# A change to a kernel

A Trainium2 kernel in raw Bass. Each change is traced through the code before it is run; then its result is given, and at the end why.

## The inputs

From the reference program:

~~~python
D_MODEL = 1024
BATCH = 1
SEQ = 512
DEPTH = 2
DEC_BATCH = 8
DEC_SEQ = 4
PAST_LEN = 1024
PAGE_SIZE = 128
N_A_LAYERS = DEPTH // 2
N_B_LAYERS = DEPTH - N_A_LAYERS
CHUNK = 128
A_WIDTH = 3 * D_MODEL // 4
A_GROUPS = 4
A_GROUP_DIM = A_WIDTH // A_GROUPS
MEM_TOKENS = 256
MEM_HEADS = 4
MEM_HEAD_DIM = 64
MEM_WIDTH = MEM_HEADS * MEM_HEAD_DIM
HEAD_DIM = 64
NSA_HEADS = A_WIDTH // HEAD_DIM
NSA_KV_HEADS = 4
GQA_GROUP = NSA_HEADS // NSA_KV_HEADS
NSA_WIDTH = NSA_HEADS * HEAD_DIM
KV_WIDTH = NSA_KV_HEADS * HEAD_DIM
N_BRANCH = 3
CMP_BLOCK = 32
CMP_STRIDE = 16
CMP_RATIO = CMP_BLOCK // CMP_STRIDE
CMP_HIDDEN = 2 * HEAD_DIM
SEL_BLOCK = 64
SEL_TOPK = 16
WINDOW = 512
SEL_Q_BLOCK = 32
ROPE_THETA = 500000.0
ROPE_DIM = HEAD_DIM // 4
D_FF = 4 * D_MODEL
DEEPNORM_ALPHA = (2.0 * DEPTH) ** 0.25
DEEPNORM_BETA = (8.0 * DEPTH) ** -0.25
LN_EPS = 1e-5
NEG = -1e30
FORCE_BONUS = 1e4
kernel_name = "yoco_gmlp_nsa_memory_decoder_step"
~~~

The reference program's inputs, by name, type and shape:

~~~text
x_prompt: float32 [1, 512, 1024]
x_sample: float32 [8, 4, 1024]
cache_cmp_kv: float32 [80, 128, 2, 4, 64]
cache_slc_kv: float32 [80, 128, 2, 4, 64]
cache_win_kv: float32 [8, 512, 2, 4, 64]
cache_mem_kv: float32 [2, 8, 256, 2, 4, 64]
page_table: int32 [8, 8]
mem_prompt: float32 [1, 256, 1024]
w_in_a: float32 [1, 1024, 1792]
ln_v_g: float32 [1, 768]
ln_v_b: float32 [1, 768]
w_spatial: float32 [1, 4, 128, 128]
b_spatial: float32 [1, 4, 128]
w_out_a: float32 [1, 1024, 1024]
w_in_b: float32 [1, 1024, 1060]
w_out_b: float32 [1, 1024, 1024]
w_kv_shared: float32 [1024, 1536]
cmp_pe: float32 [32, 2, 64]
w_phi1: float32 [32, 2, 64, 128]
w_phi2: float32 [2, 128, 64]
w_mem_kv: float32 [2, 1024, 512]
ln1_g: float32 [2, 1024]
ln1_b: float32 [2, 1024]
ln2_g: float32 [2, 1024]
ln2_b: float32 [2, 1024]
w_up: float32 [2, 1024, 4096]
w_down: float32 [2, 4096, 1024]
~~~

## The kernel

This version passes the check below. Parts that the changes do not touch are left out, as marked.

~~~python
from contextlib import ExitStack
import numpy as np
import concourse.bass as bass
from concourse import mybir
F32 = mybir.dt.float32
F32R = mybir.dt.float32r
I32 = mybir.dt.int32
ACT = mybir.ActivationFunctionType
ALU = mybir.AluOpType
AX = mybir.AxisListType.X
P = 128
D = 1024
KD = D // P
SEQ, NB, DEC = 512, 8, 4
SAMP = NB * DEC
TOK = SEQ + SAMP
HALF = TOK // 2
NQT = SEQ // P
# ... lines 19 to 21 left out
HD = 64
NH, NG, GQ = 12, 4, 3
FF = 4096
MEM = 256
PAST, PAGE = 1024, 128
STRIDE = 16
NSTR = PAST // STRIDE
NCS = NSTR - 1
NCP = SEQ // STRIDE - 1
ROW = 2 * NG * HD
# ... lines 32 to 35 left out
QROWS = NG * GQ * DEC
C_ID, C_ONE, C_CAUS, C_CMP, C_VAL = 0, 128, 256, 768, 896
C_COS, C_SIN, C_NEW, C_WIN = 897, 937, 977, 1037
C_OV, C_SUMR, C_J, C_BD, C_REP, C_K8, C_K16, C_EPS, C_MIX = 1041, 1055, 1103, 1117, 1125, 1157, 1158, 1159, 1160
NCONST = 1160
SLOT = 2048
# ... lines 42 to 74 left out
def weight_slots(w):
# ... lines 76 to 82 left out
    def down(m, half, tile):
        rows = m[half * FF // 2:(half + 1) * FF // 2, tile * P:(tile + 1) * P]
# ... lines 85 to 107 left out
def build(nc, w, o, scratch):
    with ExitStack() as ctx:
        base = [(nc.sbuf_base + 31) // 32 * 32]
        def sb(name, shape, dt=F32, at=None):
            size = int(np.prod(shape[1:])) * 4
            if at is None:
                at = base[0]
                base[0] += (size + 31) // 32 * 32
            addr[name] = at
            return nc.alloc_sbuf_tensor_at(name, shape, dt, offset=at)
        addr = {}
        def sem(name):
            return ctx.enter_context(nc.semaphore(name))
        ps = ctx.enter_context(nc.psum_tensor("ps", [P, 8, 512], F32))
        cst = sb("cst", [P, NCONST])
# ... lines 123 to 126 left out
        w_raw = sb("w_raw", [P, 2, SLOT])
        w_hi = sb("w_hi", [P, 2, SLOT], F32R)
        w_lo = sb("w_lo", [P, 2, SLOT], F32R)
        arena = sb("arena", [P, 2 * 16 * TOK])
        h_hi = sb("h_hi", [P, 16, TOK], F32R, at=addr["arena"])
        h_lo = sb("h_lo", [P, 16, TOK], F32R, at=addr["arena"] + 16 * TOK * 4)
        xalt = sb("xalt", [P, 2 * KD * TOK], F32, at=addr["x_hi"])
        walt = sb("walt", [P, 4 * SLOT], F32, at=addr["w_hi"])
# ... lines 135 to 142 left out
        vc_s = sb("vc_s", [NSTR, NB, NG * HD])
# ... lines 144 to 153 left out
        stat = sb("stat", [P, 64])
        lnbuf = sb("lnbuf", [P, 8 * TOK], F32, at=addr["sum1"])
        assert addr["tmp"] + 2 * TOK * 4 == addr["sum1"] + 8 * TOK * 4
# ... lines 157 to 162 stand in the diff
            return t[:, k * TOK:(k + 1) * TOK]
        def x3(t):
            return t[:, 0:KD * TOK].rearrange("p (k t) -> p k t", k=KD)
        ident = cst[:, C_ID:C_ID + P]
        ones = cst[:, C_ONE:C_ONE + P]
        def region(t, at, *shape, parts=P):
            n = int(np.prod(shape))
            v = t[0:parts, at:at + n]
            names = "abcd"[:len(shape)]
            if len(shape) == 1:
                return v
            return v.rearrange(f"p ({' '.join(names)}) -> p {' '.join(names)}",
                               **{x: s for x, s in zip(names[:-1], shape[:-1])})
# ... lines 176 to 233 left out
        def product(out, terms, inc=None):
            for n, (lhsT, rhs) in enumerate(terms):
                mm = nc.tensor.matmul(out, lhsT, rhs, start=n == 0, stop=n == len(terms) - 1)
            if inc is not None:
                mm.then_inc(inc, 1)
        def split_terms(a_hi, a_lo, b_hi, b_lo):
            return [(a_hi, b_hi), (a_hi, b_lo), (a_lo, b_hi)]
        def feature_tile(pe, par, bank, c0, nk, width, src_hi, src_lo, late=None):
            wv_hi = w_hi[:, par, 0:nk * width].rearrange("p (k c) -> p k c", c=width)
            wv_lo = w_lo[:, par, 0:nk * width].rearrange("p (k c) -> p k c", c=width)
            for half in range(2):
                cols = slice(half * HALF, (half + 1) * HALF)
                for k in range(nk):
                    if late is not None and half == 0 and k == late[0]:
                        pe.wait_ge(h_lo_ready, late[1])
                    terms = split_terms(wv_hi[:, k, c0:c0 + P], wv_lo[:, k, c0:c0 + P],
# ... lines 250 to 268 left out
        def pe_token_slot(pe, s, t0, n_tok_tiles, a_hi, a_lo, width):
# ... lines 270 to 272 left out
            for j in range(n_tok_tiles):
# ... lines 274 to 276 left out
                terms = []
# ... lines 278 to 303 left out
        def act_square(act, src, par, ready, ready_at, ln, step, cols=slice(0, TOK)):
# ... lines 305 to 307 left out
        def pool_sums(pool, src, par, ready, ready_at, ln, step, cols=slice(0, TOK)):
# ... lines 309 to 366 left out
        def half_tile(pe, par, bank, c0, nk, width, src_hi, src_lo, half, midway=None):
# ... lines 368 to 515 left out
        def each(eng, count, body, last_apart, first_apart=False):
# ... lines 517 to 692 left out
        turned = sem("turned")
# ... lines 694 to 752 left out
        def pe_compress_turn(pe, raw, n0, n_str, first_wait, cs=(0, 1)):
# ... lines 754 to 766 left out
        def compress_copy(eng, who, dst, n0, n_str, free_at, cs=(0, 1)):
# ... lines 768 to 782 left out
        def pe_compress_hidden(pe, q, src, wts, n0, n_seq, n_str, cs=(0, 1)):
            for c in cs:
# ... lines 785 to 792 left out
                for s in range(8):
                    nc.tensor.matmul(out, wts[:, s, c, :], src[:, c, s, :], start=s == 0, stop=False,
                                     skip_group_check=True)
                for s in range(8):
                    nxt = src[:, c, s, :].rearrange("p (a n) -> p a n", n=n_str)[:, :, 1:n_str]
                    mm = nc.tensor.matmul(out1, wts[:, 8 + s, c, :], nxt, start=False, stop=s == 7,
                                          skip_group_check=True)
# ... lines 800 to 807 left out
        def pe_compress_out(pe, q, src, n_seq, n_str):
# ... lines 809 to 812 left out
            for h in range(NG):
                e, pr = h % 2, h // 2
                nc.tensor.matmul(ps[HD * e:HD * e + HD, 0, pr * per:(pr + 1) * per], phi2[:, 0, :],
                                 src[:, 0, h * per:(h + 1) * per], start=True, stop=True)
            for b in range(n_seq):
                for h in range(NG):
                    at = h * per + b * n_str
# ... lines 820 to 937 left out
        def act_stage1(act):
# ... lines 939 to 943 left out
            for s in range(W_MEM, W_MEM + 4):
# ... lines 945 to 952 left out
                for j in range(2):
                    t = 2 * s + j
                    act.wait_ge(tile_done, t + 1)
                    nc.scalar.activation(mkv[:, s // 2, j, 256 * (s % 2):256 * (s % 2) + 256],
                                         ps[:, 2 * (t % 2), 0:256], ACT.Copy).then_inc(read_act, 1)
            meet(act, 1)
        def dve_stage1(dve):
            for n in range(14):
                dve.wait_ge(x_turned, n + 1)
                k = 4 * (n % 2)
                bank = ps[:, 4 + n % 4, :]
                if n < 10:
                    m, c = (P, P * (n // 2)) if n < 8 else (SAMP, SEQ)
                    nc.vector.tensor_copy(resid[:, k:k + 4, c:c + m],
                                          bank[:, 0:4 * m].rearrange("p (k m) -> p k m", k=4)).then_inc(x_read, 1)
# ... lines 968 to 976 left out
            for s in range(W_MEM, W_MEM + 5):
                if s >= 2:
                    dve_split(dve, s)
                if s in (W_MEM + 2, W_MEM + 3):
                    k = s - W_MEM - 2
                    dve.wait_ge(x_hi_ready, k + 1)
                    nc.vector.tensor_tensor(x3(x_lo)[:, 4 * k:4 * k + 4, :], resid[:, 4 * k:4 * k + 4, :],
                                            x3(x_hi)[:, 4 * k:4 * k + 4, :].bitcast(F32), ALU.subtract)
            meet(dve, 1)
# ... lines 986 to 994 stand in the diff
            owners = []
            for u in att["items"]:
                owners += ["act", "dve", "act", "dve"] if u["block"] else ["dve" if u["pos"] == u["tiles"] - 1 else "act"]
# ... lines 998 to 1004 stand in the diff
            return att["pt"][:, at:at + j["n"] * j["tiles"]].rearrange("p (c x) -> p c x", x=P * j["tiles"])
        def pe_att(pe, att, sm):
            items, jobs = att["items"], att["jobs"]
            done = 0
            for n in range(len(items) + SUM_LAG):
                if n < len(items):
                    u = items[n]
                    if u["group"] is not None:
# ... lines 1013 to 1019 stand in the diff
                        for i in range(NQT):
                            for r in range(GQ):
                                at = 32 * (GQ * i + r)
# ... lines 1023 to 1025 left out
                    else:
                        for x, (lhsT, rhs) in enumerate(u["terms"]):
                            mm = nc.tensor.matmul(ps[:, bank, 0:u["n"]], lhsT, rhs, start=x == 0,
                                                  stop=x == len(u["terms"]) - 1)
                    mm.then_inc(sm["scored"], 1)
# ... lines 1031 to 1037 stand in the diff
                                wait_copied(pe, att, sm, ev + i - 2)
                            for r in range(GQ):
                                at = 32 * (GQ * i + r)
                                mm = nc.tensor.transpose(ps[0:32, 6 + (ev + i) % 2, r * P:(r + 1) * P],
                                                         att["pc"][:, at:at + 32], ident)
                            mm.then_inc(sm["turned"], 1)
                    else:
                        if ev >= 2:
                            wait_copied(pe, att, sm, ev - 2)
                        for c in range(0, u["n"], P):
                            mm = nc.tensor.transpose(ps[:, 6 + ev % 2, c:c + P], att["p"][:, v % 5, c:c + P], ident)
                        mm.then_inc(sm["turned"], 1)
                while done < len(jobs) and jobs[done]["due"] == n - SUM_LAG:
# ... lines 1051 to 1057 stand in the diff
                    else:
                        for t in range(j["tiles"]):
                            wait_copied(pe, att, sm, events_before(att, j["due"] - t))
                        pt = pt_place(att, done)
                        chunks = j["n"] // P
# ... lines 1063 to 1065 left out
                    mm.then_inc(sm["summed"], 1)
                    done += 1
        def att_copy(eng, who, att, sm, v):
            u, ev = att["items"][v], events_before(att, v)
# ... lines 1070 to 1084 stand in the diff
                    nc.scalar.activation(dst, src, ACT.Copy).then_inc(sm["pt_act"], 1)
                else:
                    nc.vector.tensor_copy(dst, src).then_inc(sm["pt_dve"], 1)
        def act_att(act, att, sm, before):
            items, outs, done = att["items"], att["outs"], 0
            for n in range(len(items) + SUM_LAG + 1):
                before(act, n)
                v = n - TURN_LAG - 1
                if 0 <= v < len(items):
# ... lines 1094 to 1111 stand in the diff
                    done += 1
        def dve_att(dve, att, sm, before):
            def chained(ins):
                c = dve_chain(ins)
                dve.wait_ge(dve_step, c)
            items, outs, done = att["items"], att["outs"], 0
            for n in range(len(items) + SUM_LAG + 2):
                before(dve, n)
                v = n - TURN_LAG - 1
                if 0 <= v < len(items) and items[v]["block"]:
                    att_copy(dve, "dve", att, sm, v)
# ... lines 1123 to 1131 stand in the diff
                        chained(nc.vector.tensor_reduce(cst_sum, pc3, AX, ALU.add))
                        chained(nc.vector.reciprocal(cst_sum, cst_sum))
                        nc.vector.tensor_tensor(cst_w.rearrange("p (i r) -> p i r", r=GQ),
                                                cst_sum.rearrange("p (i r) -> p i r", r=GQ), u["gate"],
                                                ALU.mult).then_inc(sm["weight"], 1)
                    else:
# ... lines 1138 to 1150 stand in the diff
                                                          strided(cst[:, C_CMP + 32 * i:C_CMP + 32 * i + 1], (0, GQ), (1, 32)),
                                                          ALU.add)
                        chained(ins)
                        chained(nc.vector.tensor_reduce(att["pc_st"][:, 0:12], pc3, AX, ALU.max))
                        nc.vector.tensor_tensor(pc3, pc3, strided(att["pc_st"][:, 0:1], (1, 12), (0, 32)),
                                                ALU.subtract).then_inc(sm["max_ready"], 1)
                    elif u["mask"] is None:
                        sc = ps[:, 2 + n % 4, 0:u["n"]]
                        chained(nc.vector.reduce_max(stat[:, r:r + 1], sc, AX))
                        nc.vector.tensor_scalar(stat[:, 4 + r:5 + r], stat[:, r:r + 1], -SCALE, None,
                                                ALU.mult).then_inc(sm["max_ready"], 1)
                    else:
                        sc = ps[:, 2 + n % 4, 0:u["n"]]
                        nc.vector.tensor_tensor_reduce(sc, sc, u["mask"], -SCALE, -3 * NEG, ALU.add, ALU.min,
                                                       stat[:, 4 + r:5 + r]).then_inc(sm["max_ready"], 1)
                v = n - TURN_LAG - 1
                if 0 <= v < len(items) and not items[v]["block"]:
# ... lines 1168 to 1181 stand in the diff
                                            ALU.mult).then_inc(sm["normed"], 1)
                else:
                    pr = att["p"][:, n % 5, 0:u["n"]]
# ... lines 1185 to 1189 left out
                    ins.then_inc(sm["normed"], 1)
        def no_prep(eng, n):
            return
        def act_samples(act, k0):
            nc.scalar.activation(x3(x_hi)[:, k0:KD, SEQ:TOK], o_s[:, k0:KD, :], ACT.Copy).then_inc(samples_hi, 1)
        def dve_samples(dve, k0, times):
            dve.wait_ge(samples_hi, times)
            nc.vector.tensor_tensor(x3(x_lo)[:, k0:KD, SEQ:TOK], o_s[:, k0:KD, :],
                                    x3(x_hi)[:, k0:KD, SEQ:TOK].bitcast(F32), ALU.subtract)
        def mem_sems(name):
            return {k: sem(f"{name}_{k}") for k in
                    ("k_in0", "k_in1", "v_in", "q_ready", "turned", "kt_ready", "scored", "max_ready", "exp_done", "normed",
                     "p_turned", "pt_ready", "summed", "merged")}
        def pool_mem_key(pool, l, M, sm, b):
            kv = w["cache_mem_kv"][l].rearrange("b (p s) c h d -> b p s (c h d)", s=2)
            if b >= 2:
                pool.wait_ge(sm["turned"], M["past"]["turned"] + b - 1)
# ... lines 1207 to 1252 left out
                mm = nc.tensor.transpose(ps[:, 7, 8 * x:8 * x + 8], M["sums"][:, x * P:(x + 1) * P], ident[0:8, 0:8])
# ... lines 1254 to 1267 left out
        def dve_mem(dve, M, sm):
# ... lines 1269 to 1277 left out
            nc.vector.tensor_scalar(stat[:, 17:18], stat[:, 16:17], -SCALE, None, ALU.mult).then_inc(sm["max_ready"], 1)
# ... lines 1279 to 1285 left out
            nc.vector.tensor_copy(M["sums"][:, 8 * P:16 * P].rearrange("p (b c) -> p b c", b=2),
                                  ps[0:8, 2:4, :]).then_inc(sm["normed"], 1)
            dve.wait_ge(sm["p_turned"], M["past"]["p_turned"] + 2)
# ... lines 1289 to 1313 left out
        ws = region(arena, 15232, 4, P)
        wst = region(arena, 15744, 4, P)
# ... lines 1316 to 1322 stand in the diff
        def group_parts(n):
            g = 2 * (n // 3)
            return [[(g, slice(0, P))], [(g, slice(0, HD)), (g + 1, slice(HD, P))], [(g + 1, slice(0, P))]][n % 3]
        def mem_att(qt, kt, rows):
            items, jobs, outs = [], [], []
# ... lines 1328 to 1342 left out
        def att_a():
            items, jobs, outs = mem_att(qm_a, km_a, mkv[:, 0, :, :])
# ... lines 1345 to 1348 left out
        att_first = att_a()
# ... lines 1350 to 1545 left out
        v_bank = region(arena, 6400, 5, 2, 256)
# ... lines 1547 to 1605 left out
        def pe_kv_first(pe):
            def place(p):
# ... lines 1608 to 1611 left out
            def normed(p0, half, midway=None):
# ... lines 1613 to 1655 left out
        def act_stage3(act):
# ... lines 1657 to 1671 left out
            for c in range(5):
                if c < 4:
                    act_split(act, W_INB + c + 1)
                for j in range(5):
                    t = T_INB + 5 * c + j
                    act.wait_ge(tile_done, t + 1)
                    if c < 3:
                        for first, n in Q_RUNS[c]:
                            to, at = q_place(first), 64 * (first - 4 * c)
# ... lines 1681 to 1694 left out
        def dve_stage3(dve):
# ... lines 1696 to 1708 left out
            for g in range(NG):
                e, pr = g % 2, g // 2
# ... lines 1711 to 1714 left out
        def pool_stage3(pool):
            nc.gpsimd.memset(q_bd[:, :, :, :], 0.0).then_inc(q_bd_clear, 1)
            names = ("cmp", "slc", "win")
            for c in range(6):
                br, kv = c // 2, c % 2
                if kv == 0:
                    pool.wait_ge(roped, br + 1)
# ... lines 1722 to 1724 left out
                done = kv_out[c] if c < 2 else outputs
                pool.dma_start(o[names[br] + "_p"].rearrange("(j p) v x -> v p j x", p=P)[kv], src[:, 0:4, :]).then_inc(done, 16)
                if br < 2:
                    dst = o[names[br] + "_s"][:, kv, :]
                    pool.dma_start(dst, src[0:SAMP, NQT, :]).then_inc(done, 16)
                else:
                    for b in range(NB):
                        pool.dma_start(o["win_s"][b, 512 - DEC:512, kv, :], src[DEC * b:DEC * b + DEC, NQT, :]).then_inc(outputs, 16)
            pool.wait_ge(gates_ready, 1)
            pool.dma_start(scratch, gm[0:SAMP, NQT, 0:36]).then_inc(gates_out, 16)
# ... lines 1735 to 1740 left out
        MB = {"v": region(xalt, 0, NB, 2, 256), "k": region(xalt, 4096, 2, 2, 256), "kt": region(xalt, 5120, 2, 2, MEM),
              "q": region(xalt, 6144, 2, NB, P), "p": region(xalt, 8192, 256), "pt": region(xalt, 8448, 2, P), "qt": qm_b,
              "sums": region(xalt, 4096, 16 * P, parts=8),
# ... lines 1744 to 1750 stand in the diff
        cmp_p_in = sem("cmp_p_in")
        small = {}
        at = 4096
        for name, parts, dims in (("pc", QROWS, (NB, 64)), ("pct", 64, (NB, QROWS)), ("pgt", 64, (NB, QROWS)),
                                  ("imp", QROWS, (NB, 14)), ("eq", QROWS, (NB, 14)), ("bias", QROWS, (NB, 16)), ("bx", QROWS, (P,)),
                                  ("snew", QROWS, (2, NB, DEC)), ("mx", QROWS, (NB, 2, 3)), ("st", QROWS, (4, NB))):
# ... lines 1757 to 1759 left out
        c_scored, c_centred, c_exp, c_normed = (sem(f"c_{x}") for x in ("scored", "centred", "exp", "normed"))
        c_turned, c_copied, c_gated, c_imp, c_imp_read, c_imp2, c_done = (
            sem(f"c_{x}") for x in ("turned", "copied", "gated", "imp", "imp_read", "imp2", "done"))
        slc_in = [sem("slc_in_0"), sem("slc_in_1"), sem("slc_in_2")]
        s_turned, s_read_a, s_read_d, s_scored, s_max, s_exp, s_normed, s_summed, s_moved, s_sum_turned, s_out = (
            sem(f"s_{x}") for x in ("turned", "read_act", "read_dve", "scored", "max", "exp", "normed",
                                    "summed", "moved", "sum_turned", "out"))
        slc_places = [w_raw[:, :, :].rearrange("p a c -> p (a c)"), xalt[:, 0:4096], xalt[:, 4096:8192]]
        slc = [x.rearrange("p (s x) -> p s x", s=8) for x in slc_places]
        win = [region(arena, 0, 4, 512), region(arena, 2048, 4, 512), region(lnbuf, 0, 4, 512)]
        kts = region(walt, 0, 2, 1024)
        ktw = region(walt, 2048, 2, 512)
# ... lines 1772 to 1782 stand in the diff
        ptc = region(lnbuf, 2560, NQT, GQ * P, parts=32)
        def nsa_att(items, jobs, outs):
            tile_jobs = len(jobs)
            for g in range(NG):
                e, pr = g % 2, g // 2
# ... lines 1788 to 1817 left out
        def att_b():
            items, jobs, outs = nsa_att(*mem_att(qm_b, km_b, mkv_b))
            return {"items": items, "jobs": jobs, "outs": outs, "p": region(lnbuf, 0, 5, 512), "pt": region(walt, 0, 3 * 1536),
                    "pc": region(arena, 16960, 384), "pc_st": region(arena, 17344, 36), "ptc": ptc}
        att_second = att_b()
        k_hi_ready, k_lo_ready, q_hi_ready, kc_hi_ready = (sem(x) for x in ("k_hi_ready", "k_lo_ready", "q_hi_ready", "kc_hi_ready"))
        def first_item(g):
            return 16 + 25 * g
        def prep_at(n):
            return next((g for g in range(NG) if n == (2 if g == 0 else first_item(g - 1) + 8)), None)
        def q_part(g):
            e, pr = g % 2, g // 2
            return q_t[HD * e:HD * e + HD, GQ * pr:GQ * pr + GQ, 0:SEQ]
        def k_part(g):
            e, pr = g % 2, g // 2
# ... lines 1833 to 1837 left out
        def act_prep(act, n):
            if n == 0:
                for e in range(2):
                    half = slice(HD * e, HD * e + HD)
                    ins = nc.scalar.activation(strided(kcs[half, e, 0, 0:1], (128, 2), (1, 32)), kc_p[half, :, :], ACT.Copy)
                ins.then_inc(kc_hi_ready, 1)
            g = prep_at(n)
# ... lines 1845 to 1853 stand in the diff
            if n == 0:
                dve.wait_ge(kc_hi_ready, 1)
# ... lines 1856 to 1870 left out
            nc.vector.tensor_tensor(ks[g % 2][own(g), :, 1, :], k_part(g), ks[g % 2][own(g), :, 0, :].bitcast(F32),
                                    ALU.subtract).then_inc(k_lo_ready, 1)
            dve.wait_ge(q_hi_ready, g + 1)
            nc.vector.tensor_tensor(qs[g % 2][other(g), :, :], q_part(g), qs[g % 2][own(g), :, :].bitcast(F32),
                                    ALU.subtract).then_inc(q_lo_ready, 1)
        def sp_prep(sp):
            for g in range(NG):
# ... lines 1878 to 1884 stand in the diff
            pool_mem_first(pool, 1, MB, mem_b)
            pool_mem_rest(pool, 1, MB, mem_b)
            src = o["cmp_p"].rearrange("(n s) v x -> n (s v x)", s=STRIDE)
            pool.dma_start(walt[0:32, 0:STRIDE * ROW], src).then_inc(cmp_p_in, 16)
            load_phi1(pool, phi1_b, phi1_b_in)
            slc_load(0)
            pool.wait_ge(turned, 80)
            pool.dma_start(mkv_b[:, :, :], o["mem_kv"][1].rearrange("(j p) x -> p j x", p=P)).then_inc(mkv_b_in, 16)
            pool.wait_ge(blocks, 5)
            pool.wait_ge(mem_b["merged"], 2)
            for b in range(NB):
                if b >= 3:
                    pool.wait_ge(s_summed, b - 2)
                if b >= 1:
# ... lines 1899 to 1904 stand in the diff
        def pe_stage4(pe):
            pe_mem(pe, MB, mem_b)
# ... lines 1907 to 1913 left out
            pe.wait_ge(mem_b["merged"], 2)
# ... lines 1915 to 1945 left out
            nc.tensor.matmul(ps[0:QROWS, 3, 0:14 * NB], cst[0:QROWS, C_SUMR:C_SUMR + QROWS],
                             small["imp"].rearrange("p b j -> p (b j)"), start=True, stop=True).then_inc(c_imp2, 1)
            def turn_keys(b):
# ... lines 1949 to 1951 left out
                for x in range(6):
                    n = s_group(b, x)
                    bank_wait(n)
                    for s in range(4):
                        src = slc[b % 3][:, 4 * (x % 2) + s, :] if x < 4 else win[b % 3][:, s, :]
                        pr = x // 2 if x < 4 else x - 4
                        mm = nc.tensor.transpose(ps[:, 4 + n % 3, s * P:(s + 1) * P], src[:, pr * P:(pr + 1) * P], ident)
                    mm.then_inc(s_turned, 1)
            def bank_wait(n):
# ... lines 1961 to 1966 stand in the diff
                pe.wait_ge(s_read_a, s_group(b, 4) // 2 + 1)
                pe.wait_ge(s_read_d, s_group(b, 5) // 2 + 1)
# ... lines 1969 to 1972 left out
            def turn_probs(b):
# ... lines 1974 to 1979 left out
                mm.then_inc(s_turned, 1)
# ... lines 1981 to 1984 left out
                for br in range(2):
                    mm = nc.tensor.transpose(ps[0:SAMP, 4 + (n + 1) % 3, QROWS * (4 + br):QROWS * (5 + br)],
                                             p_new[:, br, :], ident[0:QROWS, 0:QROWS])
                mm.then_inc(s_turned, 1)
# ... lines 1989 to 2008 stand in the diff
            for b in range(NB):
                score(b)
# ... lines 2011 to 2023 left out
        def s_group(b, x):
            if x < 6:
                return max(8 * b - 2, 0) + x
# ... lines 2027 to 2050 stand in the diff
        def act_stage4(act):
            act_mem(act, MB, mem_b)
            compress_copy(act, "act", xc_b, 64, 32, None)
            act_compress_gelu(act, 4, gel_b, P)
            act.wait_ge(c_centred, 1)
            nc.scalar.activation(small["pc"][:, :, 0:NCS], small["pc"][:, :, 0:NCS], ACT.Exp, scale=SCALE).then_inc(c_exp, 1)
            def move_sums(b):
# ... lines 2058 to 2066 stand in the diff
                nc.scalar.activation(p_win, ps[0:QROWS, 2, :], ACT.Exp, bias=nm[:, 1:2], scale=SCALE, accum_out=sm[:, 1:2])
                nc.scalar.activation(small["snew"][:, 1, b, :], small["snew"][:, 1, b, :], ACT.Exp,
                                     bias=nm[:, 1:2], scale=SCALE, accum_out=sm[:, 3:4]).then_inc(s_exp, 1)
# ... lines 2070 to 2076 left out
                if b >= 1:
                    move_sums(b - 1)
# ... lines 2079 to 2088 stand in the diff
        def bcast(ap, n):
            return strided(ap[:, 0:1], (ap.ap[1][0], NB), (0, n))
        def dve_stage4(dve):
# ... lines 2092 to 2106 left out
            nc.vector.tensor_tensor(live, sc, bcast(st[:, 0, :], NCS), ALU.subtract).then_inc(c_centred, 1)
# ... lines 2108 to 2118 left out
            nc.vector.tensor_tensor(live, live, bcast(st[:, 2, :], NCS), ALU.mult).then_inc(c_normed, 1)
# ... lines 2120 to 2123 left out
            nc.vector.tensor_tensor(live, live, bcast(gs[:, :, 0], NCS), ALU.mult).then_inc(c_gated, 1)
# ... lines 2125 to 2127 left out
            nc.vector.tensor_copy(small["pgt"][0:NCS, :, :], ps[0:NCS, 5, 0:NB * QROWS].rearrange("p (b m) -> p b m", b=NB)
                                  ).then_inc(c_copied, 1)
# ... lines 2130 to 2133 left out
            chained(nc.vector.tensor_tensor(eq, imp2, bcast(st[:, 3, :], 14), ALU.is_equal))
            chained(nc.vector.tensor_tensor(eq, eq, j3, ALU.mult))
            chained(nc.vector.tensor_reduce(st[:, 0, :], eq, AX, ALU.max))
# ... lines 2137 to 2142 stand in the diff
                copied = dve_chain(nc.vector.tensor_copy(bx.rearrange("p (j i) -> p j i", j=16),
                                                         strided(small["bias"][:, b, 0:1], (1, 16), (0, 8))))
                if b >= 1:
                    nc.vector.memset(p_new[:, :, DEC * (b - 1):DEC * b], 0.0)
                dve.wait_ge(s_scored, 2 * b + 1)
                edge = strided(ps[0:QROWS, 2, 0:1], (P, 4))
                chained(nc.vector.tensor_tensor(edge, edge, cst[0:QROWS, C_WIN:C_WIN + 4], ALU.add))
# ... lines 2150 to 2155 stand in the diff
                    sc = ps[0:QROWS, x, :].rearrange("p (s i) -> p s i", s=4)
                    ins = nc.vector.tensor_tensor_reduce(sc, sc, strided(bx[:, 0:1], (0, 4), (1, P)), 1.0,
# ... lines 2158 to 2177 left out
            dve.wait_ge(s_sum_turned, NB)
            for g in range(NG):
                e, pr = g % 2, g // 2
# ... lines 2181 to 2225 left out
        def _(sp):
# ... lines 2227 to 2244 left out
        def _(pool):
# ... lines 2246 to 2257 left out
        def _(pe):
# ... lines 2259 to 2269 left out
        def _(act):
# ... lines 2271 to 2282 left out
        def _(dve):
# ... lines 2284 to 2322 left out
~~~

## The check

Each version is built for the chip and then run in the instruction-level simulator with its race detector on. The run must end, and the outputs must be finite and agree with the reference within bounds. A version can fail by a data race, a semaphore race, a deadlock, NaN or inf, wrong values, a read of memory that it has not written, or a refusal by the build. The simulator fills memory that was never written with NaN and refuses most reads of bytes that still belong to an earlier tile. The race detector takes semaphore waits and drains, with what follows from them, as order. Queue order serves between TensorE's matmuls and transposes, except in the row-tile case below; on another engine it does not order a compute instruction's write after an earlier compute instruction's read, whatever the distance. It also counts as data races, when nothing orders them, two engines on one PSUM bank and 32-partition quadrant, reads included; two matmuls from different row tiles of one tiling mode into one bank and quadrant; and two Pool instructions in which different Q7 cores both read or both write the same 16 partitions, the cores being counted from each operand's start partition. A wait on an engine's compute instruction covers its earlier compute instructions. Most reads of SBUF or PSUM bytes last written under another tensor's name are refused, padding included.

## Change 1, to the kernel above

~~~diff
--- before.py
+++ after.py
@@ -157,6 +157,10 @@
         qs = [sb("qs0", [P, GQ, SEQ], F32R, at=addr["arena"]), sb("qs1", [P, GQ, SEQ], F32R, at=addr["arena"] + 4 * 3584)]
         ks = [sb("ks0", [P, 2, 2, SEQ], F32R, at=addr["arena"] + 4 * 1536),
               sb("ks1", [P, 2, 2, SEQ], F32R, at=addr["walt"] + 4 * 6144)]
+        slc_r = [sb("slc_r0", [P, 4096], F32R, at=addr["w_raw"]), sb("slc_r1", [P, 4096], F32R, at=addr["xalt"]),
+                 sb("slc_r2", [P, 4096], F32R, at=addr["xalt"] + 4 * 4096)]
+        win_r = [sb("win_r0", [P, 2048], F32R, at=addr["arena"] + 4 * 0), sb("win_r1", [P, 2048], F32R, at=addr["arena"] + 4 * 2048), sb("win_r2", [P, 2048], F32R, at=addr["lnbuf"] + 4 * 0)]
+        pt_r = sb("pt_r", [P, 12 * 112], F32R, at=addr["lnbuf"] + 4 * 2048)
         kcs = sb("kcs", [P, NG, 2, 32], F32R, at=addr["lnbuf"] + 4 * 4096)
         assert base[0] <= nc.sbuf_usable_end, base[0]
         def x_tile(t, k):
@@ -986,9 +990,18 @@
         def strided(start, *dims):
             return bass.AP(start.tensor, start.offset, [list(start.ap[0])] + [list(d) for d in dims])
         TURN_LAG, SUM_LAG = 4, 6
-        def att_sems(name):
-            return {k: sem(f"{name}_{k}") for k in
-                    ("scored", "max_ready", "exp_done", "weight", "normed", "turned", "pt_act", "pt_dve", "summed", "hi", "lo")}
+        ATT_SIGNALS = ("scored", "max_ready", "exp_done", "weight", "normed", "turned", "pt_act", "pt_dve", "summed", "hi", "lo")
+        att_sem = {k: sem(f"att_{k}") for k in ATT_SIGNALS}
+        def att_sems(past):
+            return {**att_sem, "past": past}
+        def after(sm, k, n):
+            return sm[k], sm["past"][k] + n
+        def att_totals(att):
+            n, events = len(att["items"]), events_before(att, len(att["items"]))
+            owners = [event_reader(att, ev)[0] for ev in range(events)]
+            return {**{k: n for k in ("scored", "max_ready", "exp_done", "weight", "normed")}, "turned": events,
+                    "pt_act": owners.count("act"), "pt_dve": owners.count("dve"), "summed": len(att["jobs"]),
+                    "hi": len(att["outs"]), "lo": len(att["outs"])}
         def events_before(att, n):
             return sum(4 if u["block"] else 1 for u in att["items"][:n])
         def event_reader(att, ev):
@@ -998,7 +1011,7 @@
             return owners[ev], owners[:ev + 1].count(owners[ev])
         def wait_copied(eng, att, sm, ev):
             who, v = event_reader(att, ev)
-            eng.wait_ge(sm["pt_act"] if who == "act" else sm["pt_dve"], v)
+            eng.wait_ge(*after(sm, "pt_act" if who == "act" else "pt_dve", v))
         def pt_place(att, job, parts=P):
             j = att["jobs"][job]
             at = 1536 * (j["slot"] % 3)
@@ -1013,7 +1026,7 @@
                         pe.wait_ge(q_lo_ready, u["group"] + 1)
                         pe.wait_ge(dup_in[u["group"] % 2], 16 * (u["group"] // 2 + 1))
                     if n >= 4:
-                        pe.wait_ge(sm["exp_done"], n - 3)
+                        pe.wait_ge(*after(sm, "exp_done", n - 3))
                     bank = 2 + n % 4
                     if u["block"]:
                         pe.wait_ge(kc_ready, 1)
@@ -1031,7 +1044,7 @@
                 v = n - TURN_LAG
                 if 0 <= v < len(items):
                     u, ev = items[v], events_before(att, v)
-                    pe.wait_ge(sm["normed"], v + 1)
+                    pe.wait_ge(*after(sm, "normed", v + 1))
                     if u["block"]:
                         for i in range(NQT):
                             if ev + i >= 2:
@@ -1051,7 +1064,7 @@
                     j = jobs[done]
                     out = ps[HD * j["e"]:HD * j["e"] + HD, j["out"] % 2, 0:P * j["tiles"]]
                     if j["first"] and j["out"] >= 2:
-                        pe.wait_ge(sm["lo"], j["out"] - 1)
+                        pe.wait_ge(*after(sm, "lo", j["out"] - 1))
                     if j["block"] is not None:
                         wait_copied(pe, att, sm, j["block"])
                         mm = nc.tensor.matmul(out, j["v"](0), j["src"], start=True, stop=False)
@@ -1070,15 +1083,15 @@
             for i in range(NQT if u["block"] else 1):
                 if event_reader(att, ev + i)[0] != who:
                     continue
-                eng.wait_ge(sm["turned"], ev + i + 1)
+                eng.wait_ge(*after(sm, "turned", ev + i + 1))
                 bank = ps[:, 6 + (ev + i) % 2, :]
                 if u["block"]:
                     if u["free_at"]:
-                        eng.wait_ge(sm["summed"], u["free_at"] + 3 * i)
+                        eng.wait_ge(*after(sm, "summed", u["free_at"] + 3 * i))
                     dst, src = att["ptc"][:, i, :], bank[0:32, 0:GQ * P]
                 else:
                     if u["free_at"]:
-                        eng.wait_ge(sm["summed"], u["free_at"])
+                        eng.wait_ge(*after(sm, "summed", u["free_at"]))
                     dst = pt_place(att, u["job"])[:, :, u["pos"] * P:(u["pos"] + 1) * P]
                     src = bank[:, 0:u["n"]].rearrange("p (c x) -> p c x", x=P)
                 if who == "act":
@@ -1094,18 +1107,18 @@
                     att_copy(act, "act", att, sm, v)
                 if n < len(items):
                     u, r = items[n], n % 4
-                    act.wait_ge(sm["max_ready"], n + 1)
+                    act.wait_ge(*after(sm, "max_ready", n + 1))
                     if u["block"]:
                         nc.scalar.activation(att["pc"], att["pc"], ACT.Exp, scale=SCALE).then_inc(sm["exp_done"], 1)
                     else:
                         if n >= 5:
-                            act.wait_ge(sm["turned"], events_before(att, n - 4))
+                            act.wait_ge(*after(sm, "turned", events_before(att, n - 4)))
                         nc.scalar.activation(att["p"][:, n % 5, 0:u["n"]], ps[:, 2 + n % 4, 0:u["n"]], ACT.Exp,
                                              bias=stat[:, 4 + r:5 + r], scale=SCALE if u["mask"] is None else -1.0,
                                              accum_out=stat[:, 8 + r:9 + r]).then_inc(sm["exp_done"], 1)
                 while done < len(outs) and outs[done]["due"] == n - SUM_LAG - 1:
                     x = outs[done]
-                    act.wait_ge(sm["summed"], x["jobs"])
+                    act.wait_ge(*after(sm, "summed", x["jobs"]))
                     src = ps[HD * x["e"]:HD * x["e"] + HD, done % 2, 0:x["cols"]]
                     nc.scalar.activation(x["hi"], src.rearrange("p (a t) -> p a t", a=x["hi"].shape[1]),
                                          ACT.Copy).then_inc(sm["hi"], 1)
@@ -1123,9 +1136,9 @@
                 v = n - 2
                 if 0 <= v < len(items):
                     u, r = items[v], v % 4
-                    dve.wait_ge(sm["exp_done"], v + 1)
+                    dve.wait_ge(*after(sm, "exp_done", v + 1))
                     if v >= 4:
-                        dve.wait_ge(sm["normed"], v - 3)
+                        dve.wait_ge(*after(sm, "normed", v - 3))
                     if u["block"]:
                         pc3 = att["pc"].rearrange("p (a n) -> p a n", n=32)
                         cst_sum, cst_w = att["pc_st"][:, 12:24], att["pc_st"][:, 24:36]
@@ -1138,13 +1151,13 @@
                         nc.vector.reciprocal(stat[:, 12 + r:13 + r], stat[:, 8 + r:9 + r]).then_inc(sm["weight"], 1)
                 if n < len(items):
                     u, r = items[n], n % 4
-                    dve.wait_ge(sm["scored"], n + 1)
+                    dve.wait_ge(*after(sm, "scored", n + 1))
                     if n >= 4:
-                        dve.wait_ge(sm["exp_done"], n - 3)
+                        dve.wait_ge(*after(sm, "exp_done", n - 3))
                     if u["block"]:
                         pc3 = att["pc"].rearrange("p (a n) -> p a n", n=32)
                         if u["turned"]:
-                            dve.wait_ge(sm["turned"], u["turned"])
+                            dve.wait_ge(*after(sm, "turned", u["turned"]))
                         for i in range(NQT):
                             ins = nc.vector.tensor_tensor(pc3[:, GQ * i:GQ * i + GQ, :],
                                                           ps[:, 2 + n % 4, 96 * i:96 * i + 96].rearrange("p (a n) -> p a n", n=32),
@@ -1168,14 +1181,14 @@
                     att_copy(dve, "dve", att, sm, v)
                 while done < len(outs) and outs[done]["due"] == n - SUM_LAG - 2:
                     x = outs[done]
-                    dve.wait_ge(sm["hi"], done + 1)
+                    dve.wait_ge(*after(sm, "hi", done + 1))
                     src = ps[HD * x["e"]:HD * x["e"] + HD, done % 2, 0:x["cols"]]
                     nc.vector.tensor_tensor(x["lo"], src.rearrange("p (a t) -> p a t", a=x["hi"].shape[1]),
                                             x["hi"].bitcast(F32), ALU.subtract).then_inc(sm["lo"], 1)
                     done += 1
         def pool_att(pool, att, sm):
             for n, u in enumerate(att["items"]):
-                pool.wait_ge(sm["weight"], n + 1)
+                pool.wait_ge(*after(sm, "weight", n + 1))
                 if u["block"]:
                     pc3 = att["pc"].rearrange("p (a n) -> p a n", n=32)
                     nc.gpsimd.tensor_tensor(pc3, pc3, strided(att["pc_st"][:, 24:25], (1, 12), (0, 32)),
@@ -1316,7 +1329,7 @@
         bsp = region(arena, 16256, 4, P)
         wbd = region(arena, 16768, 4, SAMP, parts=SAMP)
         km_a = region(arena, 16896, 2, MEM)
-        mem_a, ua, samples_hi = mem_sems("mem"), att_sems("ua"), sem("samples_hi")
+        mem_a, ua, samples_hi = mem_sems("mem"), att_sems({k: 0 for k in ATT_SIGNALS}), sem("samples_hi")
         MA = {"v": region(arena, 7616, NB, 2, 256), "k": region(arena, 0, 2, 2, 256), "kt": region(arena, 1024, 2, 2, MEM),
               "q": region(arena, 2048, 2, NB, P), "p": region(arena, 4096, 256), "pt": region(arena, 4352, 2, P), "qt": qm_a,
               "sums": region(arena, 0, 16 * P, parts=8), "past": {k: 0 for k in mem_a}}
@@ -1744,7 +1757,7 @@
               "past": {"k_in0": 16 * NB // 2, "k_in1": 16 * NB // 2, "v_in": 16 * NB, "q_ready": 2, "turned": NB, "kt_ready": NB,
                        "scored": NB, "max_ready": 1, "exp_done": 2, "normed": 2, "p_turned": 2, "pt_ready": 1, "summed": 1,
                        "merged": 1}}
-        mem_b, ub = mem_a, att_sems("ub")
+        mem_b, ub = mem_a, att_sems(att_totals(att_first))
         phi1_b = region(arena, 0, 16, 2, P)
         xc_b = region(arena, 4096, 2, 8, P)
         gel_b = region(arena, 6144, 2, P)
@@ -1772,11 +1785,14 @@
         p_sel = region(walt, 3072, 1024, parts=QROWS)
         p_win = region(walt, 4096, 512, parts=QROWS)
         p_new = region(walt, 4608, 2, SAMP, parts=QROWS)
-        pt_s = region(walt, 4672, 12, QROWS)
+        pt_s = pt_r[:, :].rearrange("p (s m) -> p s m", m=112)
+        P_LO = 64
+        s_pt_hi, s_pt_lo, s_v_hi, s_v_lo_slc, s_v_lo_win = (
+            sem(f"s_{x}") for x in ("pt_hi", "pt_lo", "v_hi", "v_lo_slc", "v_lo_win"))
         pt_n = region(walt, 5248, 2, QROWS, parts=SAMP)
         mkv_b = region(walt, 6144, 2, 512)
         km_b = region(walt, 7168, 2, MEM)
-        sums_s = region(walt, 5376, 2, 256, parts=24)
+        sums_s = region(walt, 5376, 2, 256, parts=112)
         mkv_b_in = sem("mkv_b_in")
         km_b_turned = sem("km_b_turned")
         km_b_read = sem("km_b_read")
@@ -1845,9 +1861,9 @@
             if g is None:
                 return
             if g == 1:
-                act.wait_ge(ub["summed"], 4)
+                act.wait_ge(*after(ub, "summed", 4))
             if g >= 2:
-                act.wait_ge(ub["scored"], first_item(g - 1))
+                act.wait_ge(*after(ub, "scored", first_item(g - 1)))
             nc.scalar.activation(ks[g % 2][own(g), :, 0, :], k_part(g), ACT.Copy).then_inc(k_hi_ready, 1)
             nc.scalar.activation(qs[g % 2][own(g), :, :], q_part(g), ACT.Copy).then_inc(q_hi_ready, 1)
         def dve_prep(dve, n):
@@ -1878,7 +1894,18 @@
                 sp.wait_ge(k_lo_ready, g + 1)
                 sp.dma_start(ks[g % 2][other(g), :, :, :].bitcast(F32), ks[g % 2][own(g), :, :, :].bitcast(F32)).then_inc(dup_in[g % 2], 16)
         slc_rows = w["cache_slc_kv"].rearrange("n (a s) c h d -> (n a) (s c h d)", s=8)
+        def v_parts(place, rows, n):
+            raw, split = (x.rearrange("p (s x) -> p s x", s=n) for x in (place, rows[:, :]))
+            return raw[:, :, 256:512], split[:, :, 0:256], split[:, :, 256:512]
+        def slc_v(b):
+            return v_parts(slc_places[b % 3], slc_r[b % 3], 8)
+        def win_v(b):
+            return v_parts(win[b % 3].rearrange("p s x -> p (s x)"), win_r[b % 3], 4)
         def pool_stage4(pool):
+            def v_low(b):
+                pool.wait_ge(s_v_hi, 2 * b + 2)
+                raw, hi, lo = slc_v(b)
+                nc.gpsimd.tensor_tensor(lo, raw, hi.bitcast(F32), ALU.subtract).then_inc(s_v_lo_slc, 1)
             def slc_load(b):
                 nc.gpsimd.indirect_dma_start(slc_places[b % 3], None, slc_rows,
                                              bass.IndirectOffsetOnAxis(rows_s[:, b:b + 1], 0)).then_inc(slc_in[b % 3], 16)
@@ -1899,6 +1926,11 @@
                     slc_load(b)
                 pool.dma_start(win[b % 3], w["cache_win_kv"][b].rearrange("(p s) c h d -> p s (c h d)", s=4)
                                ).then_inc(slc_in[b % 3], 16)
+                if b == 2:
+                    v_low(0)
+                if b >= 2:
+                    v_low(b - 1)
+            v_low(NB - 1)
             meet(pool, 4)
             pool_att(pool, att_second, ub)
             meet(pool, 5)
@@ -1961,6 +1993,9 @@
                 if n >= 3:
                     reader, v = s_reader(n - 3)
                     pe.wait_ge(s_read_a if reader == "act" else s_read_d, v)
+                    probs = [b for b in range(NB) if s_group(b, 6) == n - 3]
+                    if probs:
+                        pe.wait_ge(s_pt_lo, probs[0] + 1)
             def score(b):
                 if b >= 1:
                     pe.wait_ge(s_exp, 2 * b)
@@ -1989,20 +2024,27 @@
             def values(b):
                 pe.wait_ge(s_read_a, s_group(b, 6) // 2 + 1)
                 pe.wait_ge(s_read_d, s_group(b, 7) // 2 + 1)
-                for pr in range(2):
-                    c, vc = 24 * pr, slice(256 + P * pr, 256 + P * pr + P)
-                    terms = [(pt_s[:, s, c:c + 24], slc[b % 3][:, s, vc]) for s in range(8)]
-                    terms += [(pt_s[:, 8 + s, c:c + 24], win[b % 3][:, s, vc]) for s in range(4)]
-                    terms += [(small["pgt"][0:NCS, b, c:c + 24], vc_s[0:NCS, b, P * pr:P * pr + P])]
-                    terms += [(pt_n[:, br, c:c + 24], v_bank[0:SAMP, NQT, br, P * pr:P * pr + P]) for br in range(2)]
-                    at = 256 * (b % 2) + P * pr
-                    product(ps[0:24, 7, at:at + P], terms, s_summed if pr else None)
+                pe.wait_ge(s_v_lo_slc, b + 1)
+                pe.wait_ge(s_v_lo_win, b + 1)
+                at = 256 * (b % 2)
+                (_, s_hi, s_lo), (_, w_hi_, w_lo_) = slc_v(b), win_v(b)
+                chunks = [(hi[:, x, :], lo[:, x, :]) for hi, lo, n in ((s_hi, s_lo, 8), (w_hi_, w_lo_, 4)) for x in range(n)]
+                for c, parts in enumerate(chunks):
+                    for x, v in enumerate(parts):
+                        nc.tensor.matmul(ps[0:112, 7, at:at + 256], pt_s[:, c, :], v, start=c == 0 and x == 0, stop=False,
+                                         skip_group_check=True)
+                terms = [(small["pgt"][0:NCS, b, :], vc_s[0:NCS, b, :])]
+                terms += [(pt_n[:, br, :], v_bank[0:SAMP, NQT, br, :]) for br in range(2)]
+                for x, (p, v) in enumerate(terms):
+                    mm = nc.tensor.matmul(ps[0:QROWS, 7, at:at + 256], p, v, start=False, stop=x == 2, skip_group_check=True)
+                mm.then_inc(s_summed, 1)
             def turn_sums(b):
                 pe.wait_ge(s_moved, b + 1)
                 for pr in range(2):
                     c = QROWS * b + 24 * pr
-                    mm = nc.tensor.transpose(ps[:, 3, c:c + 24], sums_s[:, b % 2, P * pr:P * pr + P], ident[0:24, 0:24])
-                mm.then_inc(s_sum_turned, 1)
+                    product(ps[:, 3, c:c + 24], [(sums_s[r:r + QROWS, b % 2, P * pr:P * pr + P],
+                                                  cst[r:r + QROWS, C_ID + r + 24 * pr:C_ID + r + 24 * pr + 24])
+                                                 for r in (0, P_LO)], s_sum_turned if pr else None)
             pe.wait_ge(c_copied, 2)
             turn_keys(0)
             pe.wait_ge(c_done, 1)
@@ -2027,24 +2069,37 @@
             return 8 * b + x + (6 if b < NB - 1 else 0)
         def s_reader(n):
             return ("act", n // 2 + 1) if n % 2 == 0 else ("dve", n // 2 + 1)
+        def probs_copy(eng, who, b, x, bank):
+            chunks, n = (slice(0, 8), 8) if x == 6 else (slice(8, 12), 4)
+            hi, lo = pt_s[:, chunks, 0:QROWS], pt_s[:, chunks, P_LO:P_LO + QROWS]
+            src = bank[:, 0:n * QROWS].rearrange("p (s m) -> p s m", m=QROWS)
+            if who == "act":
+                ins = nc.scalar.activation(hi, src, ACT.Copy)
+                ins.then_inc(s_read_a if x == 6 else s_pt_hi, 1)
+                return
+            if x == 6:
+                eng.wait_ge(s_read_a, s_group(b, 6) // 2 + 1)
+                nc.vector.tensor_tensor(lo, src, hi.bitcast(F32), ALU.subtract).then_inc(s_pt_lo, 1)
+            else:
+                eng.wait_ge(s_pt_hi, b + 1)
+                nc.vector.tensor_copy(pt_n[:, :, :], bank[0:SAMP, 4 * QROWS:6 * QROWS].rearrange("p (s m) -> p s m", m=QROWS))
+                nc.vector.tensor_tensor(lo, src, hi.bitcast(F32), ALU.subtract).then_inc(s_read_d, 1)
         def s_copy(eng, who, b, xs):
             for x in xs:
                 if b == NB:
                     return
                 n = s_group(b, x)
-                if s_reader(n)[0] != who:
+                if x < 6 and s_reader(n)[0] != who:
                     continue
                 eng.wait_ge(s_turned, n + 1)
                 bank = ps[:, 4 + n % 3, :]
+                if x >= 6:
+                    probs_copy(eng, who, b, x, bank)
+                    continue
                 if x < 4:
                     moves = [(kts[:, x // 2, 512 * (x % 2):512 * (x % 2) + 512], bank)]
-                elif x < 6:
+                else:
                     moves = [(ktw[:, x - 4, :], bank)]
-                elif x == 6:
-                    moves = [(pt_s[:, 0:8, :], bank[:, 0:8 * QROWS].rearrange("p (s m) -> p s m", m=QROWS))]
-                else:
-                    moves = [(pt_s[:, 8:12, :], bank[:, 0:4 * QROWS].rearrange("p (s m) -> p s m", m=QROWS)),
-                             (pt_n[:, :, :], bank[0:SAMP, 4 * QROWS:6 * QROWS].rearrange("p (s m) -> p s m", m=QROWS))]
                 for dst, src in moves:
                     ins = nc.scalar.activation(dst, src, ACT.Copy) if who == "act" else nc.vector.tensor_copy(dst, src)
                 ins.then_inc(s_read_a if who == "act" else s_read_d, 1)
@@ -2058,9 +2113,16 @@
                 act.wait_ge(s_summed, b + 1)
                 if b >= 2:
                     act.wait_ge(s_sum_turned, b - 1)
-                nc.scalar.activation(sums_s[:, b % 2, :], ps[0:24, 7, 256 * (b % 2):256 * (b % 2) + 256],
+                nc.scalar.activation(sums_s[:, b % 2, :], ps[0:112, 7, 256 * (b % 2):256 * (b % 2) + 256],
                                      ACT.Copy).then_inc(s_moved, 1)
+            def v_high(b):
+                if b == NB:
+                    return
+                act.wait_ge(s_turned, s_group(b, 5) + 1)
+                for raw, hi, _ in (win_v(b), slc_v(b)):
+                    nc.scalar.activation(hi, raw, ACT.Copy).then_inc(s_v_hi, 1)
             s_copy(act, "act", 0, range(6))
+            v_high(0)
             for b in range(NB):
                 act.wait_ge(s_max, 2 * b + 1)
                 nm, sm = stat[0:QROWS, 38:40], stat[0:QROWS, 40:44]
@@ -2079,10 +2141,11 @@
                 s_copy(act, "act", b + 1, range(1, 3))
                 s_copy(act, "act", b + 1, range(3, 6))
                 s_copy(act, "act", b, range(6, 8))
+                v_high(b + 1)
             move_sums(NB - 1)
             meet(act, 4)
             act_att(act, att_second, ub, act_prep)
-            act.wait_ge(ub["summed"], len(att_second["jobs"]))
+            act.wait_ge(*after(ub, "summed", len(att_second["jobs"])))
             act_split(act, W_OUTB)
             act_samples(act, 0)
             meet(act, 5)
@@ -2137,6 +2200,7 @@
             chained(nc.vector.tensor_tensor(eq, j3, bcast(st[:, 0, :], 14), ALU.is_equal))
             nc.vector.tensor_scalar(small["bias"][:, :, 1:15], eq, NEG, None, ALU.mult).then_inc(c_done, 1)
             dve.wait_ge(c_done, 1)
+            nc.vector.memset(pt_s[:, :, QROWS:P_LO].bitcast(F32), 0.0)
             s_copy(dve, "dve", 0, range(6))
             for b in range(NB):
                 bx = small["bx"]
@@ -2150,6 +2214,9 @@
                 chained(nc.vector.reduce_max(mx[:, b, 1, 0:1], ps[0:QROWS, 2, :], AX))
                 chained(nc.vector.tensor_reduce(stat[0:QROWS, 37:38], mx[:, b, 1, :], AX, ALU.max))
                 nc.vector.tensor_scalar(stat[0:QROWS, 39:40], stat[0:QROWS, 37:38], -SCALE, None, ALU.mult).then_inc(s_max, 1)
+                dve.wait_ge(s_v_hi, 2 * b + 1)
+                raw, hi, lo = win_v(b)
+                nc.vector.tensor_tensor(lo, raw, hi.bitcast(F32), ALU.subtract).then_inc(s_v_lo_win, 1)
                 dve.wait_ge(s_scored, 2 * b + 2)
                 dve.wait_ge(dve_step, copied)
                 for x in range(2):
~~~

### Trace

1. The hunks, in order.
 - Aliases: `slc_r` (F32R over `w_raw` and `xalt`), `win_r` (over arena and lnbuf), `pt_r` (lnbuf words 2048 to 3392).
 - Attention semaphores: one shared set `att_sem` with a `past` offset through `after`. The printed att waits are rewritten, `ua` has past 0, and `ub` has past `att_totals(att_first)`.
 - `pt_s` moves to `pt_r` as 12 chunks of 112 columns, `sums_s` grows to 112 partitions, and five semaphores are new.
 - `slc_v`/`win_v` views; Pool `v_low`; Act `v_high`; DVE window low part and memset.
 - `bank_wait` gains `s_pt_lo`; `values` becomes hi/lo products into `ps[0:112, 7, ...]`.
 - `turn_sums` turns two transposes into two-term products into bank 3.
 - `probs_copy` splits groups 6 and 7; `move_sums` moves 112 rows.

2. Space and names. lnbuf holds 8*544 = 4352 words. `win_r2` takes 0..2048, `pt_r` takes 12*112 = 1344 words to 3392, and `kcs` takes 4096..4352, so these three are disjoint. `ptc` at 2560 belongs to `act_att` and `dve_att`, which Act reaches after `meet(act, 4)`. Every column of `pt_s` has a writer under that name: 0:48 hi, 48:64 the memset, 64:112 lo. `sums_s` covers walt 5376..5888; `pt_n` ends at 5344 and `mkv_b` starts at 6144. No overlap shows in the printed regions.

3. Shared attention semaphores. Could an old `ua` increment meet a `ub` wait? `ub` waits start at the totals of `att_first`, so they need every `ua` increment plus new ones. For example, `scored` for item 0 needs n_a + 1. `turned` counts 4 events per block item, and `pt_act`/`pt_dve` are counted from `event_reader`, the same function that picks the copier. The `hi` and `lo` totals are one per out, matching one increment per out. The offsets agree. The stage barriers that separate the two uses are mostly left out.

4. Value split, order of access. Does the hi write destroy keys still needed? `v_high(b)` waits `s_turned >= s_group(b, 5) + 1`, and PE transposes groups 0 to 5 of `b` in order, so the wait covers all key reads; hi goes to columns 0:256, the key half. Window hi then slc hi each increment `s_v_hi`: 2b+1 after the window, 2b+2 after slc. DVE waits `2 * b + 1` before the window low part, and Pool waits `2 * b + 2` in `v_low`. The low part overwrites raw in place, element for element. The raw read uses the name the load wrote; the later matmul reads use `slc_r`/`win_r`, the names Act, Pool and DVE wrote.

5. Pool progress. At b=2 Pool does load 2, `v_low(0)`, `v_low(1)`. `v_low(1)` needs `s_v_hi >= 4`, given at the end of Act's b=0 trip, which needs keys 1 turned; load 1 was already issued. At b=3 Pool waits `s_summed >= 1`, which is `values(0)`, and that needs `s_v_lo_slc >= 1` from `v_low(0)`, already done. Then `v_low(2)` runs. A middle trip b=5 waits `s_summed >= 3`, needing `v_low(2)`, done at b=3. `v_low(7)` follows the loop. No cycle is visible.

6. Probability copies. Group 6 of b=0 is n = 12, even: Act writes hi and increments `s_read_a`. DVE waits `s_read_a >= 7` before reading the same bank, so no two readers share it. Group 7 is n = 13: Act increments `s_pt_hi`, DVE waits for it, then increments `s_read_d`, as `s_reader(13)` expects. For n = 15, which reuses n = 12's bank, `bank_wait` adds `s_pt_lo >= 1`, covering DVE's read. For b=7, group 6 is n = 62, also even, so the parity holds.

7. `values`. The first chunk starts with `start=True` on `ps[0:112, 7, at:at + 256]`, 256 columns inside one bank, and 23 more matmuls accumulate. The three extra terms write rows 0:48 with `start=False`, and their bits are already set. Contractions are 128, 63 and 32 partitions, all starting at partition 0. Rows 64:112 hold the product of the low probabilities. The start for the next `b` clears bits over the whole bank, but the previous group is complete and its data stays. This closes.

8. `turn_sums`. Is its accumulation ordered? The code for each `pr` is `product(ps[:, 3, c:c + 24], [... for r in (0, P_LO)], ...)`.
 - First matmul, r = 0: lhsT `sums_s[0:48, b % 2, ...]`, rhs `cst[0:48, ...]`. Contraction is 48 partitions from 0, output `ps[:, 3, 0:24]`.
 - Second matmul, r = 64: lhsT `sums_s[64:112, ...]`, rhs `cst[64:112, C_ID + 64 ...]`. Contraction is 48 partitions from 64, same output, `start=False`.

 A contraction of 48 rows fits a 64-row tile, and the Trainium skill's TensorE page says the row tile follows the start partition of `lhsT`/`rhs`. So the first sits in row tile 0 and the second in row tile 64 of one mode, each 128 columns wide since the output has 128 partitions.

9. What stands between these two? `product` issues `nc.tensor.matmul` in a plain loop and attaches an increment only to the last one; no `pe.wait_ge` falls between the terms. The single wait in `turn_sums` is `s_moved`, ahead of both. The check counts two matmuls from different row tiles of one tiling mode into one bank and quadrant as a race, and queue order does not serve across row tiles. The Trainium skill's PSUM page agrees: different row tiles cannot access one bank at the same time, software must synchronise them, and the pair was measured raising the collision error. Here both write all four quadrants of bank 3, the same 24 columns, and the second adds onto the first. The removed code used one transpose with 24 partitions from 0 per `pr`, so it had no second row tile.

10. Could the pair be read as one full-array tile? The second begins at partition 64, so it cannot be a 128-row tile. At 48 rows the first needs only 64. The pr = 1 pair repeats the conflict at columns 24:48. Every `b` does it, beginning with `turn_sums(0)`.

11. Remaining places. `ks` waits through `after(ub, ...)` keep their old meaning with the offset. `ident[0:24, 0:24]` gives way to identity slices on the diagonal, so values would be the sum of hi and lo rows. The WAR on `pt_s` between `values(b)` and the next hi copy depends on PE's loop order in left-out lines and is not judged.

12. Weighing. Offsets, splits, names and Pool progress close on printed lines. The two-row-tile accumulation in `turn_sums` is unordered on every schedule, and nothing found is met before it. The forecast is that the race detector will report a data race on PSUM bank 3.

Verdict before the run: it fails with a data race (chance of passing: 8 in 100).

### Result

The version failed with a data race.

~~~text
PsumBankConflict: PSUM bank conflict (core 0): PE WRITE(ps) and the earlier PE WRITE(ps) both use PSUM bank 3, partitions 0-31, and nothing orders them: the earlier instruction is PE instruction #6897 and engine PE is only synchronized with PE instructions through #6876. PSUM collision: two Tensor Engine matmuls from different row tiles (stationary operands at SBUF partitions 0 and 64, tiling mode 64x128) write the same PSUM bank quadrant (partitions 0-127 and 0-127) without ordering. The PE array runs different row tiles of one tiling mode concurrently; on trn2 this is NRT error 1004 (PSUM_COLLISION) at 4 or more fp32 columns per matmul and silently wrong sums at 1-2 columns.
Prior Instruction I-7502 :  PE Matmult wait:S[s_moved]>=1 out=[dt.float32@ps_set+1536:[[4096, 128], [1, 24]]] in=[dt.float32@cst_49_set:[[1160, 48], [1, 24]], dt.float32@walt_60_set+5376:[[8192, 48], [1, 128]]] start_tensor_calc=True stop_tensor_calc=False tile_size=(64, 128) tile_position=(0, 0) 
Current Instruction I-7503 :  PE Matmult out=[dt.float32@ps_set+1536:[[4096, 128], [1, 24]]] in=[dt.float32@cst_49_set+74304:[[1160, 48], [1, 24]], dt.float32@walt_60_set+529664:[[8192, 48], [1, 128]]] start_tensor_calc=False stop_tensor_calc=True tile_size=(64, 128) tile_position=(64, 0) 
~~~

## Trying a fix

Steps 8 and 9 found this: I-7502 at `tile_position=(0, 0)` and I-7503 at `(64, 0)` are the two terms of `turn_sums`, both writing bank 3. Both need one row tile: contract all 112 rows and let the identity columns select the high or low rows.

~~~diff
--- before.py
+++ after.py
@@ -2043,6 +2043,6 @@
                 for pr in range(2):
                     c = QROWS * b + 24 * pr
-                    product(ps[:, 3, c:c + 24], [(sums_s[r:r + QROWS, b % 2, P * pr:P * pr + P],
-                                                  cst[r:r + QROWS, C_ID + r + 24 * pr:C_ID + r + 24 * pr + 24])
+                    product(ps[:, 3, c:c + 24], [(sums_s[:, b % 2, P * pr:P * pr + P],
+                                                  cst[0:112, C_ID + r + 24 * pr:C_ID + r + 24 * pr + 24])
                                                  for r in (0, P_LO)], s_sum_turned if pr else None)
             pe.wait_ge(c_copied, 2)
~~~

Both terms now start at partition 0 with 112 rows, so they share one full-height row tile and queue order serves the accumulation. Columns 24 * pr and 64 + 24 * pr of the identity still add the same two rows. Rows 48 to 63 are now read too; they are finite, being products with the zeroed columns of `pt_s`, and `move_sums` copies them. A second fault in left-out loop order could still show, but the printed waits close. Chance of passing: 85 in 100.

The patched version passed the check.

It was not run on a chip. The patch cures the fault: both terms start at partition 0 and contract 112 rows, so they share one row tile and queue order serves them. It adds no wait and gives up no part of the change; each term only contracts more rows, the zero products in rows 48 to 63 among them. No other printed place shows the slip.

## Why change 1 failed

The deciding rule is stated in the check, and the Trainium skill's PSUM page agrees: different row tiles of one tiling mode must not write one PSUM bank and quadrant unsynchronised. TensorE queue order does not serve there, even inside one accumulation group.

Before the change, each `pr` had a single transpose whose operand started at partition 0, so no second row tile existed.

A chip would be harmed too: the skill page reports the collision error for matmuls as wide as these.

The trace in hindsight. The forecast was right. Steps 8 and 9 decided it, and both hold. The tile size in the message confirms the 64-row tile that step 8 inferred from 48 rows.

The recounts hold as well: 12*112 = 1344, groups 12, 13 and 62 for the probabilities, and 24 chunk matmuls before the three extra terms.

Step 3 rested partly on left-out stage barriers. The failing run did not settle them. The patched version keeps them unchanged and passed, which settles them for the simulator.

Step 11 was wrong that the reuse of `pt_s` depends on left-out PE lines. In the printed loop of `act_stage4`, `move_sums(b - 1)` waits `s_summed >= b`, which covers `values(b - 1)`, before `s_copy(act, "act", b, range(6, 8))` writes the high parts for `b`. DVE writes the low parts only after waiting for Act's high copies, so both writes are ordered after the earlier reads.

To carry over. When a transpose or a single matmul becomes a sum of products over operand slices at different start partitions, work out each term's row tile: two terms of one tiling mode in different row tiles must not write the same PSUM bank and quadrant without synchronisation, even as one accumulation group.
